# A change to a kernel

A Trainium2 kernel in Tile. Each change is traced through the code before it is run; then its result is given, and at the end why.

## The inputs

From the reference program:

~~~python
D_MODEL = 1024
BATCH = 1
SEQ = 512
DEPTH = 2
DEC_BATCH = 8
DEC_SEQ = 8
PAST_LEN = 4096
PAGE_SIZE = 128
N_AB = (DEPTH + 1) // 2
N_C = DEPTH // 2
RMS_EPS = 1e-6
LN_EPS = 1e-5
RET_HEADS = 4
RET_DK = 128
RET_DV = 128
RET_WIDTH = RET_HEADS * RET_DV
RET_CHUNK = 128
ROPE_BASE = 10000.0
GM_GROUPS = 4
GM_GROUP_DIM = 128
GM_WIDTH = GM_GROUPS * GM_GROUP_DIM
GM_CHUNK = 128
AB_SPLITS = [RET_HEADS * RET_DK, 2 * RET_HEADS * RET_DK, 2 * RET_HEADS * RET_DK + RET_WIDTH,
             2 * RET_HEADS * RET_DK + 2 * RET_WIDTH, 2 * RET_HEADS * RET_DK + 2 * RET_WIDTH + GM_WIDTH]
AB_IN = 2 * RET_HEADS * RET_DK + 2 * RET_WIDTH + 2 * GM_WIDTH
AB_OUT = RET_WIDTH + GM_WIDTH
SWA_HEADS = 16
SWA_KV_HEADS = 2
SWA_HD = 64
SWA_GROUP = SWA_HEADS // SWA_KV_HEADS
WINDOW = 128
SWA_SPLITS = [SWA_HEADS * SWA_HD, (SWA_HEADS + SWA_KV_HEADS) * SWA_HD]
SWA_IN = (SWA_HEADS + 2 * SWA_KV_HEADS) * SWA_HD
SWA_OUT = SWA_HEADS * SWA_HD
D_FF = 4 * D_MODEL
def setup_inputs(seed: int = 0) -> dict:
    key = jax.random.key(seed)
    ks = jax.random.split(key, 24)
    f32 = jnp.float32
    nrm = lambda k, shape, scale: jax.random.normal(k, shape, f32) * scale
    return {
        "x_prompt": nrm(ks[0], (BATCH, SEQ, D_MODEL), 1.0),
        "x_sample": nrm(ks[1], (DEC_BATCH, DEC_SEQ, D_MODEL), 1.0),
        "state_ret": nrm(ks[2], (N_AB, DEC_BATCH, RET_HEADS, RET_DK, RET_DV), 1.0),
        "cache_swa_k": nrm(ks[3], (N_C, DEC_BATCH, WINDOW, SWA_KV_HEADS, SWA_HD), 1.0),
        "cache_swa_v": nrm(ks[4], (N_C, DEC_BATCH, WINDOW, SWA_KV_HEADS, SWA_HD), 1.0),
        "norm_mix": 1.0 + nrm(ks[5], (DEPTH, D_MODEL), 0.05),
        "norm_mlp": 1.0 + nrm(ks[6], (DEPTH, D_MODEL), 0.05),
        "norm_final": 1.0 + nrm(ks[7], (D_MODEL,), 0.05),
        "ab_w_in": nrm(ks[8], (N_AB, D_MODEL, AB_IN), D_MODEL ** -0.5),
        "ab_w_s": nrm(ks[9], (N_AB, GM_GROUPS, GM_CHUNK, GM_CHUNK), GM_CHUNK ** -0.5),
        "ab_b_s": 1.0 + nrm(ks[10], (N_AB, GM_GROUPS, GM_CHUNK), 0.1),
        "ab_ln_g": 1.0 + nrm(ks[11], (N_AB, GM_GROUPS, GM_GROUP_DIM), 0.05),
        "ab_ln_b": nrm(ks[12], (N_AB, GM_GROUPS, GM_GROUP_DIM), 0.05),
        "ab_w_o": nrm(ks[13], (N_AB, AB_OUT, D_MODEL), AB_OUT ** -0.5),
        "swa_w_qkv": nrm(ks[14], (N_C, D_MODEL, SWA_IN), D_MODEL ** -0.5),
        "swa_b_qkv": nrm(ks[15], (N_C, SWA_IN), 0.02),
        "swa_sinks": nrm(ks[16], (N_C, SWA_HEADS), 0.5),
        "swa_w_o": nrm(ks[17], (N_C, SWA_OUT, D_MODEL), SWA_OUT ** -0.5),
        "swa_b_o": nrm(ks[18], (N_C, D_MODEL), 0.02),
        "mlp_w_up": nrm(ks[19], (DEPTH, D_MODEL, D_FF), D_MODEL ** -0.5),
        "mlp_w_down": nrm(ks[20], (DEPTH, D_FF, D_MODEL), D_FF ** -0.5),
    }
def setup_inputs(seed=0):
    import zlib
    import numpy as np
    out = dict(_drawn_inputs(seed))
    spreads = {}
    factors = {'swa_sinks': 8.0, 'swa_b_o': 4.74}
    for name, (base, spread) in spreads.items():
        noise = np.random.default_rng([zlib.crc32(name.encode()), seed]).standard_normal(out[name].shape)
        drawn = base * np.exp(spread * noise) if base else spread * noise
        out[name] = __import__('jax').numpy.asarray(drawn.astype(out[name].dtype))
    for name, factor in factors.items():
        out[name] = (out[name] * factor).astype(out[name].dtype)
    return out
~~~

## The kernel

This version passes the check below. Parts that the changes do not touch are left out, as marked.

~~~python
from contextlib import ExitStack
import numpy as np
import concourse.bacc as bacc
import concourse.bass as bass
import concourse.tile as tile
from concourse import mybir
from concourse.bass_utils import run_bass_kernel_spmd
from concourse._compat import with_exitstack
F32 = mybir.dt.float32
F32R = mybir.dt.float32r
AF = mybir.ActivationFunctionType
ALU = mybir.AluOpType
AX = mybir.AxisListType
PSUM = bass.MemoryType.PSUM
P = 128
D = 1024
KC = D // P
NP = 512
NS = 64
T = NP + NS
TH = T // 2
NB = NP // P
DB = 8
DL = 8
NH = 4
W = 128
FB = 16
PAST = 4096
SCALE_R = 128 ** -0.5
SCALE_S = 64 ** -0.5
RMS_EPS = 1e-6
# ... lines 32 to 37 stand in the diff
def consts0():
    out, where = [], {}
    def put(name, a):
        a = np.asarray(a, np.float32)
        full = np.zeros((P, a.shape[1]), np.float32)
        full[: a.shape[0]] = a
        where[name] = (sum(x.shape[1] for x in out), a.shape[1])
        out.append(full)
    inv = (10000.0 ** (-np.arange(64, dtype=np.float64) / 64)).astype(np.float32)
    pos = np.concatenate([np.arange(NP), np.tile(PAST + np.arange(DL), DB)]).astype(np.float32)
    ang = inv[:, None] * pos[None, :]
    c, s = np.cos(ang), np.sin(ang)
    rot = np.stack([np.concatenate([c, c]), np.concatenate([s, -s])])
# ... lines 51 to 53 left out
    put("dec", np.concatenate(
        [np.where(diff >= 0, pow_g(h, np.maximum(diff, 0)), 0) * sc for h in range(NH)], axis=1))
    row = [np.concatenate([pow_g(h, i + 1), np.tile(pow_g(h, np.arange(DL) + 1.0), DB)]) * sc for h in range(NH)]
    put("qdec", np.broadcast_to(np.concatenate(row), (P, NH * (P + NS))))
    put("kdec", np.stack([pow_g(h, P - 1 - i) for h in range(NH)], axis=1))
    t = np.arange(NS)
    put("kdecs", np.stack([pow_g(h, DL - 1 - t % DL) for h in range(NH)], axis=1))
    ds = t[None, :] % DL - t[:, None] % DL
    same = (t[None, :] // DL == t[:, None] // DL) & (ds >= 0)
# ... lines 63 to 66 left out
    return np.concatenate(out, axis=1), where, rot.astype(np.float32)
def consts1():
# ... lines 69 to 71 left out
    band = (rel >= 0) & (rel <= W)
    l = np.arange(P)[:, None] % DL
    w = np.arange(P)[None, :]
    cache = (W + l - w >= 0) & (W + l - w <= W)
    t = np.arange(NS)[None, :]
    parts, where, off = [], {}, 0
    new = np.concatenate([(t // DL == b) & (t % DL <= l) for b in range(DB)], axis=1)
    for name, a in (("band", band), ("cache", cache), ("new", new)):
        where[name] = (off, a.shape[1])
        off += a.shape[1]
        parts.append(np.where(a, 0.0, MINF).astype(np.float32))
    return np.concatenate(parts, axis=1), where
C0, C0W, ROT = consts0()
C1, C1W = consts1()
COL = {"mix0": 0, "mlp0": 8, "mix1": 16, "mlp1": 24, "fin": 32, "b_o": 40, "b_qkv": 48, "sink_s": 58}
NCOL = 59
@with_exitstack
def hybrid_step(ctx: ExitStack, tc: tile.TileContext, a, o):
    nc = tc.nc
    keep = ctx.enter_context(tc.tile_pool(name="keep", bufs=1))
    wp = ctx.enter_context(tc.tile_pool(name="wp", bufs=3))
    ps = ctx.enter_context(tc.tile_pool(name="ps", bufs=2, space=PSUM))
    def halves(ap):
        return ap.rearrange("p (a b) -> p a b", a=2)
    def acc_tile(name="acc"):
        t = ps.tile([P, 2, 512], F32, name=name, tag="acc", bufs=2)
# ... lines 98 to 110 stand in the diff
                            pattern=[[-1, P]], channel_multiplier=1)
    ones_d = keep.tile([P, P], F32, name="ones_d")
    nc.gpsimd.memset(ones_d, 1.0 / D)
# ... lines 114 to 120 stand in the diff
        lo = wp.tile([P, 1024], F32R, name="wlo", tag="wlo", bufs=3)
        nc.vector.tensor_tensor(out=lo, in0=raw, in1=hi.bitcast(F32), op=ALU.subtract)
        return hi, lo
    def gemm(srcs, xs):
        acc, view = acc_tile()
        n = len(xs)
        for pi, src in enumerate(srcs):
            hi, lo = piece(src)
            for kk in range(8):
                k = pi * 8 + kk
                xh, xl = xs[k]
                ws = slice(kk * P, (kk + 1) * P)
                for si, (w_, x_) in enumerate(((hi, xh), (hi, xl), (lo, xh))):
                    for hf in range(2):
                        nc.tensor.matmul(acc[:, hf, 0:TH], lhsT=w_[:, ws], rhs=x_[:, hf * TH:(hf + 1) * TH],
                                         start=(k == 0 and si == 0), stop=(k == n - 1 and si == 2))
        return view
# ... lines 138 to 152 stand in the diff
        return out
# ... lines 154 to 167 stand in the diff
                lo = keep.tile([P, T], F32R, name="xlo", tag="xlo", bufs=8)
                nc.scalar.activation(out=hi, in_=h[c], func=AF.Copy, scale=g)
                nc.vector.scalar_tensor_tensor(out=lo, in0=h[c], scalar=g, in1=hi.bitcast(F32),
# ... lines 171 to 183 stand in the diff
            nc.vector.tensor_tensor(out=hv, in0=view, in1=hv, op=ALU.add)
        else:
# ... lines 186 to 196 stand in the diff
                    hi = mp.tile([P, T], F32R, name="ahi", tag="ahi", bufs=FB)
                    lo = mp.tile([P, T], F32R, name="alo", tag="alo", bufs=FB)
                    sq = mp.tile([P, T], F32, name="asq", tag="asq")
                    nc.scalar.activation(out=hi, in_=t, func=AF.Square)
                    nc.scalar.activation(out=sq, in_=t, func=AF.Square)
                    nc.gpsimd.tensor_tensor(out=lo, in0=sq, in1=hi.bitcast(F32), op=ALU.subtract)
                    acts.append((hi, lo))
                for dc in range(KC):
                    view = gemm([w_down[fb, dc, 0], w_down[fb, dc, 1]], acts)
                    add_residual(dc, view)
                    if fb == 1:
# ... lines 208 to 225 stand in the diff
                                    in1=con("tris")[0:NS, None, :].broadcast_to([NS, NH, NS]), op=ALU.mult)
            ones_v = mp.tile([P, P], F32, name="ones_v", bufs=1)
# ... lines 228 to 239 stand in the diff
            def keep_out(k, src):
                hi = mp.tile([P, T], F32R, name="ohi", tag="w", bufs=NW)
                lo = mp.tile([P, T], F32R, name="olo", tag="w", bufs=NW)
                split(mp, src, hi, lo)
                outs[k] = (hi, lo)
            def rotary(view, out):
                t1 = mp.tile([P, T], F32, name="t1", tag="w", bufs=NW)
                t2 = mp.tile([P, T], F32, name="t2", tag="w", bufs=NW)
                nc.vector.tensor_tensor(out=halves(t1), in0=view, in1=halves(cosr), op=ALU.mult)
                nc.vector.tensor_tensor(out=halves(t2[0:64]), in0=view[64:128], in1=halves(sinr[64:128]), op=ALU.mult)
                nc.vector.tensor_tensor(out=halves(t2[64:128]), in0=view[0:64], in1=halves(sinr[0:64]), op=ALU.mult)
                nc.gpsimd.tensor_tensor(out=out, in0=t1, in1=t2, op=ALU.add)
            def to_tokens(src):
                tp, tq = m_tile("tp"), m_tile("tq")
                for n in range(NB):
                    nc.tensor.transpose(out=tp[:, n * P:(n + 1) * P], in_=src[:, n * P:(n + 1) * P], identity=ident)
                nc.tensor.transpose(out=tq[0:NS, 0:P], in_=src[:, NP:T], identity=ident)
                return tp, tq
            def retention(hd):
                gk = float(pow_g(hd, P))
# ... lines 260 to 266 stand in the diff
                kT = mp.tile([P, T], F32, name="kT", tag="w", bufs=NW)
                rotary(view, kT)
                tp, tq = to_tokens(vz)
                vt = mp.tile([P, NB, P], F32, name="vt", tag="w", bufs=NW)
                nc.scalar.copy(out=vt, in_=tp)
                vs = mp.tile([NS, P], F32, name="vs", tag="vs")
                nc.scalar.copy(out=vs, in_=tq[0:NS, 0:P])
                vm = mp.tile([NS, DB, P], F32, name="vm", bufs=1)
                nc.gpsimd.tensor_tensor(out=vm, in0=vs[:, None, :].broadcast_to([NS, DB, P]),
                                        in1=con("blk")[0:NS, :, None].broadcast_to([NS, DB, P]), op=ALU.mult)
                view = gemm([a["w_in"][hd]], xs)
                qT = mp.tile([P, T], F32, name="qT", tag="w", bufs=NW)
                rotary(view, qT)
                tp, tq = to_tokens(kT)
                kt = mp.tile([P, NB, P], F32, name="kt", tag="w", bufs=NW)
                nc.scalar.activation(out=kt, in_=tp, func=AF.Copy, scale=con("kdec")[:, hd:hd + 1])
                ks = mp.tile([NS, P], F32, name="ks", tag="ks")
                nc.scalar.activation(out=ks, in_=tq[0:NS, 0:P], func=AF.Copy, scale=con("kdecs")[0:NS, hd:hd + 1])
                qd = mp.tile([P, T], F32, name="qd", tag="w", bufs=NW)
                dec = con("qdec")[:, hd * (P + NS):(hd + 1) * (P + NS)]
                nc.gpsimd.tensor_tensor(out=qd[:, 0:NP].rearrange("p (n i) -> p n i", n=NB),
                                        in0=qT[:, 0:NP].rearrange("p (n i) -> p n i", n=NB),
                                        in1=dec[:, None, 0:P].broadcast_to([P, NB, P]), op=ALU.mult)
                nc.gpsimd.tensor_tensor(out=qd[:, NP:T], in0=qT[:, NP:T], in1=dec[:, P:P + NS], op=ALU.mult)
                view_g = gemm([a["w_in"][12 + hd]], xs)
                kv = m_tile("kv")
# ... lines 293 to 311 left out
                nc.vector.tensor_tensor(out=sds, in0=scs[0:NS, 0:NS], in1=con("decs")[0:NS, hd * NS:(hd + 1) * NS],
                                        op=ALU.mult)
                oT = mp.tile([P, T], F32, name="oT", tag="w", bufs=NW)
                op_ = m_tile("op")
                for n in range(NB):
                    s_ = slice(n * P, (n + 1) * P)
                    nc.tensor.matmul(op_[:, s_], lhsT=vt[:, n, :], rhs=sd[:, n, :], start=True, stop=(n == 0))
                    if n > 0:
                        nc.tensor.matmul(op_[:, s_], lhsT=st[:, n - 1, :], rhs=qd[:, s_], start=False, stop=True)
                nc.scalar.copy(out=oT[:, 0:NP], in_=op_)
                os_ = m_tile("os")
                nc.tensor.matmul(os_[:, 0:NS], lhsT=vs, rhs=sds, start=True, stop=False)
                for b in range(DB):
                    nc.tensor.matmul(os_[:, b * DL:(b + 1) * DL], lhsT=s0[:, b, :],
                                     rhs=qd[:, NP + b * DL:NP + (b + 1) * DL], start=False, stop=(b == DB - 1))
                nc.scalar.copy(out=oT[:, NP:T], in_=os_[:, 0:NS])
                for hf in range(2):
                    kvs = m_tile("kvs")
                    nc.tensor.matmul(kvs, lhsT=ks, rhs=vm[:, hf * 4:(hf + 1) * 4, :], start=True, stop=True)
                    nc.vector.scalar_tensor_tensor(out=s0[:, hf * 4:(hf + 1) * 4, :].rearrange("p b v -> p (b v)"),
                                                   in0=s0[:, hf * 4:(hf + 1) * 4, :].rearrange("p b v -> p (b v)"),
                                                   scalar=g8, in1=kvs, op0=ALU.mult, op1=ALU.add)
                nc.sync.dma_start(out=o["ret_s"][:, hd].rearrange("b d v -> d b v"), in_=s0)
                gz = mp.tile([P, T], F32, name="gz", tag="w", bufs=NW)
                nc.vector.tensor_tensor(out=halves(gz), in0=view_g, in1=rv, op=ALU.mult)
# ... lines 337 to 348 stand in the diff
            def gmlp(g):
                view = gemm([a["w_in"][20 + g]], xs)
                gz = mp.tile([P, T], F32, name="gvz", tag="w", bufs=NW)
                nc.vector.tensor_tensor(out=halves(gz), in0=view, in1=rv, op=ALU.mult)
                nc.scalar.activation(out=gz, in_=gz, func=AF.Gelu)
                view_u = gemm([a["w_in"][16 + g]], xs)
                tp, tq = to_tokens(gz)
                blocks = [(P, tp[:, n * P:(n + 1) * P]) for n in range(NB)] + [(NS, tq[0:NS, 0:P])]
                mv = mp.tile([P, NB + 1, 2], F32, name="mv", tag="mv")
                nc.gpsimd.memset(mv, 1.0)
                for n, (rows_, src) in enumerate(blocks):
                    bst = mp.tile([P, 6], F32, name="bst", tag="bst", bufs=4)
                    nc.vector.bn_stats(out=bst[0:rows_], in_=src)
# ... lines 362 to 368 stand in the diff
                                            scalar2=rl[0:rows_, n:n + 1], op0=ALU.subtract, op1=ALU.mult)
                gs = slice(g * P, (g + 1) * P)
                for rows_, ns_ in ((P, slice(0, NB)), (NS, slice(NB, NB + 1))):
                    k = ns_.stop - ns_.start
                    v_ = gvn[0:rows_, ns_, :]
                    nc.gpsimd.tensor_tensor(out=v_, in0=v_, in1=ln_g[0:rows_, None, gs].broadcast_to([rows_, k, P]),
                                            op=ALU.mult)
                    nc.gpsimd.tensor_tensor(out=v_, in0=v_, in1=ln_b[0:rows_, None, gs].broadcast_to([rows_, k, P]),
                                            op=ALU.add)
                nc.sync.dma_start(out=o["gm"][:, gs], in_=gvn[0:NS, NB, :])
                gu = mp.tile([P, T], F32, name="gu", tag="w", bufs=NW)
                nc.vector.tensor_tensor(out=halves(gu), in0=view_u, in1=rv, op=ALU.mult)
                nc.scalar.activation(out=gu, in_=gu, func=AF.Gelu)
                mx, mxs = m_tile("mx"), m_tile("mxs")
                for n in range(NB):
                    nc.tensor.matmul(mx[:, n * P:(n + 1) * P], lhsT=gvn[:, n, :], rhs=wst[:, g, :],
                                     start=True, stop=True)
                nc.tensor.matmul(mxs[:, 0:NS], lhsT=gvn[0:NS, NB, :], rhs=ws8[:, g, :], start=True, stop=True)
                om = mp.tile([P, T], F32, name="om", tag="w", bufs=NW)
                nc.vector.tensor_tensor(out=om[:, 0:NP].rearrange("p (n i) -> p n i", n=NB),
                                        in0=mx.rearrange("p (n i) -> p n i", n=NB),
                                        in1=b_s[:, None, gs].broadcast_to([P, NB, P]), op=ALU.add)
                nc.vector.tensor_tensor(out=om[:, NP:T].rearrange("p (b l) -> p b l", b=DB),
                                        in0=mxs[:, 0:NS].rearrange("p (b l) -> p b l", b=DB),
                                        in1=b_s[:, None, g * P:g * P + DL].broadcast_to([P, DB, DL]), op=ALU.add)
                nc.gpsimd.tensor_tensor(out=gu, in0=gu, in1=om, op=ALU.mult)
                keep_out(4 + g, gu)
            for i in range(NH):
                retention(i)
            for i in range(NH):
                gmlp(i)
            for dc in range(KC):
                view = gemm([a["w_o0"][dc]], outs)
                add_residual(dc, view)
                nxt.chunk(dc)
# ... lines 404 to 416 stand in the diff
                off, wd = C1W[name]
                return cst[:, off:off + wd]
# ... lines 419 to 438 stand in the diff
            for n in range(NB):
                nc.tensor.transpose(out=tp[:, n * P:(n + 1) * P], in_=vT[:, n * P:(n + 1) * P], identity=ident)
            nc.tensor.transpose(out=tq[0:NS, 0:P], in_=vT[:, NP:T], identity=ident)
            nc.tensor.transpose(out=tq[0:NS, P:2 * P], in_=kT[:, NP:T], identity=ident)
            nc.tensor.transpose(out=tq[:, 2 * P:3 * P], in_=kT[:, NP - P:NP], identity=ident)
            vt = mp.tile([P, NB, P], F32, name="vt1", bufs=1)
            nc.scalar.copy(out=vt, in_=tp)
            kvs = mp.tile([NS, 2, P], F32, name="kvs1", bufs=1)
            nc.vector.tensor_copy(out=kvs, in_=tq[0:NS, 0:2 * P])
            klast = mp.tile([P, P], F32, name="klast", bufs=1)
            nc.vector.tensor_copy(out=klast, in_=tq[:, 2 * P:3 * P])
            vs = kvs[:, 0, :]
# ... lines 451 to 498 stand in the diff
                for np_ in range(2):
                    tp = m_tile("tpp")
                    first = 1 if np_ == 0 else 0
                    for i in range(first, 4):
                        n, half = 2 * np_ + i // 2, i % 2
                        nc.tensor.transpose(out=tp[:, i * P:(i + 1) * P], in_=s[:, n, half * P:(half + 1) * P],
                                            identity=ident)
                    dst = pT[:, 2 * np_:2 * np_ + 2].rearrange("p n h i -> p (n h i)")
                    if np_ == 0:
                        nc.scalar.copy(out=dst[:, P:512], in_=tp[:, P:512])
                    else:
                        nc.vector.tensor_copy(out=dst, in_=tp)
                return pT
            def attend(c, q):
                ss = [attend_head(c, kv, q) for kv in range(2)]
                pts = [transpose_p(s) for s in ss]
                op_ = m_tile("op1")
                for n in range(NB):
                    for half in range(0 if n else 1, 2):
                        for kv in range(2):
                            nc.tensor.matmul(op_[kv * 64:(kv + 1) * 64, n * P:(n + 1) * P],
                                             lhsT=vt[:, n - 1 + half, kv * 64:(kv + 1) * 64],
                                             rhs=pts[kv][:, n, half, :],
                                             start=(half == 1 and n == 0) or (half == 0), stop=(half == 1),
                                             skip_group_check=True)
                hi, lo = outs[c]
                nc.scalar.copy(out=hi[:, 0:NP], in_=op_)
                nc.vector.tensor_tensor(out=lo[:, 0:NP], in0=op_, in1=hi.bitcast(F32)[:, 0:NP], op=ALU.subtract)
# ... lines 527 to 540 stand in the diff
                    spv = sp[:, 0:384].rearrange("p (b w) -> p b w", b=2)
                    nc.vector.tensor_tensor(out=s[:, :, 0:W], in0=spv[:, :, 0:W],
                                            in1=con("cache")[:, None, :].broadcast_to([P, 2, W]), op=ALU.add)
# ... lines 544 to 550 stand in the diff
                        nc.tensor.transpose(out=tp[0:NS, i * 256 + P:(i + 1) * 256], in_=s[:, i, P:192],
                                            identity=ident)
                    pT = mp.tile([P, 2, 2, P], F32, name="pTS", tag="pTS")
                    tv = tp.rearrange("p (b h i) -> p b h i", b=2, h=2)
                    nc.vector.tensor_copy(out=pT[:, :, 0, :], in_=tv[:, :, 0, :])
# ... lines 556 to 573 stand in the diff
                    nc.vector.tensor_tensor(out=lo[:, NP:T], in0=os_[:, c, :], in1=hi.bitcast(F32)[:, NP:T],
# ... lines 575 to 582 stand in the diff
            attend_samples()
            attend(*pending.pop())
            for dc in range(KC):
                view = gemm([a["w_o1"][dc]], outs)
                add_residual(dc, view, cols[:, COL["b_o"] + dc:COL["b_o"] + dc + 1])
# ... lines 588 to 612 stand in the diff
    "ret_s": (DB, NH, P, P),
    "gm": (NS, 512),
    "ck_p": (P, P),
    "cv_p": (P, P),
    "ck_s": (DB, W, P),
    "cv_s": (DB, W, P),
}
def layouts(i):
    def chunks(w):
        r, c = w.shape
        return w.reshape(r // P, P, c // P, P).transpose(2, 1, 0, 3)
    def down(w):
        return w.reshape(2, 2, 8, P, KC, P).transpose(0, 4, 1, 3, 2, 5)
    def cols(v):
        return v.reshape(-1, P).T
    x = np.concatenate([i["x_prompt"][0], i["x_sample"].reshape(NS, D)])
    wq = i["swa_w_qkv"][0]
    wq = np.concatenate([wq[:, :D].reshape(D, 2, 8, 64).transpose(0, 2, 1, 3).reshape(D, D), wq[:, D:]], axis=1)
# ... lines 631 to 634 left out
    sinks = i["swa_sinks"][0]
    out = {
# ... lines 637 to 645 left out
        "ws8": np.tile(ws[:, :DL, :DL].transpose(2, 0, 1), (DB, 1, DB)),
# ... lines 647 to 680 left out
~~~

## The check

Each version is built for the chip and then run in the instruction-level simulator with its race detector on. The run must end, and the outputs must be finite and agree with the reference within bounds. A version can fail by a data race, a semaphore race, a deadlock, NaN or inf, wrong values, a read of memory that it has not written, or a refusal by the build. The simulator fills memory that was never written with NaN and refuses most reads of bytes that still belong to an earlier tile. Tile gives a tile its slot at its first write; tiles of one tag take their slots in the order in which the code first writes them, while other ready work may be reordered; a deadlock over slots is found when the kernel is built.

## Change 1, to the kernel above

~~~diff
--- before.py
+++ after.py
@@ -32,6 +32,7 @@
 LN_EPS = 1e-5
 MINF = -1e30
 NW = 23
+NK = 8
 LOG_G = np.log1p(-np.exp2(-5.0 - np.arange(NH, dtype=np.float32))).astype(np.float32)
 def pow_g(h, e):
     return np.exp(LOG_G[h] * np.asarray(e, np.float32)).astype(np.float32)
@@ -98,13 +99,13 @@
         return t, t[:, :, 0:TH]
     def m_tile(name="m"):
         return ps.tile([P, 512], F32, name=name, tag="m", bufs=4)
+    cols = keep.tile([P, NCOL], F32, name="cols")
+    nc.scalar.dma_start(out=cols, in_=a["cols"])
     h = []
     for c in range(KC):
         t = keep.tile([P, T], F32, name=f"h{c}")
-        (nc.sync if c % 2 == 0 else nc.scalar).dma_start(out=t, in_=a["xT"][c])
+        nc.sync.dma_start(out=t, in_=a["xT"][c])
         h.append(t)
-    cols = keep.tile([P, NCOL], F32, name="cols")
-    nc.sync.dma_start(out=cols, in_=a["cols"])
     ident = keep.tile([P, P], F32, name="ident")
     nc.gpsimd.memset(ident, 0.0)
     nc.gpsimd.affine_select(out=ident, in_=ident, compare_op=ALU.not_equal, fill=1.0, base=0,
@@ -114,7 +115,7 @@
     eps_r = keep.tile([P, 1], F32, name="eps_r")
     nc.gpsimd.memset(eps_r, RMS_EPS)
     def piece(src):
-        raw = wp.tile([P, 1024], F32, name="raw", tag="raw", bufs=4)
+        raw = wp.tile([P, 1024], F32, name="raw", tag="raw", bufs=3)
         nc.sync.dma_start(out=raw, in_=src.rearrange("p k c -> p (k c)"))
         hi = wp.tile([P, 1024], F32R, name="whi", tag="whi", bufs=3)
         nc.scalar.copy(out=hi, in_=raw)
@@ -138,15 +139,20 @@
     def split(pool, src, hi, lo):
         nc.scalar.copy(out=hi, in_=src)
         nc.vector.tensor_tensor(out=lo, in0=src, in1=hi.bitcast(F32), op=ALU.subtract)
+    def mean_rsqrt(ones, sq, out):
+        ms = [m_tile("ms") for _ in range(2)]
+        for hf in range(2):
+            nc.tensor.matmul(ms[hf][:, 0:TH], lhsT=ones, rhs=sq[:, hf * TH:(hf + 1) * TH], start=True, stop=True)
+        x = keep.tile([P, T], F32, name="msx", tag="ks", bufs=NK)
+        for hf in range(2):
+            nc.scalar.copy(out=x[:, hf * TH:(hf + 1) * TH], in_=ms[hf][:, 0:TH])
+        newton_rsqrt(keep, x, [P, T], eps_r, RMS_EPS, "ks", out)
     def newton_rsqrt(pool, ms, shape, eps_col, eps, tag, out):
-        r0 = pool.tile(shape, F32, name="rs0", tag=tag + "a")
-        x = pool.tile(shape, F32, name="rsx", tag=tag + "b")
-        r0v, xv, outv = r0, x, out
-        if len(ms.shape) == 3 and len(shape) == 2:
-            r0v, xv, outv = halves(r0), halves(x), halves(out)
-        nc.scalar.activation(out=r0v, in_=ms, func=AF.Abs_reciprocal_sqrt, bias=eps_col)
-        nc.vector.tensor_scalar(out=xv, in0=ms, scalar1=eps, scalar2=None, op0=ALU.add)
-        nc.vector.tensor_tensor(out=x, in0=x, in1=r0, op=ALU.mult)
+        bufs = NK if pool is keep else 4
+        r0 = pool.tile(shape, F32, name="rs0", tag=tag, bufs=bufs)
+        x = pool.tile(shape, F32, name="rsx", tag=tag, bufs=bufs)
+        nc.scalar.activation(out=r0, in_=ms, func=AF.Abs_reciprocal_sqrt, bias=eps_col)
+        nc.vector.scalar_tensor_tensor(out=x, in0=ms, scalar=eps, in1=r0, op0=ALU.add, op1=ALU.mult)
         nc.vector.tensor_tensor(out=x, in0=x, in1=r0, op=ALU.mult)
         nc.vector.tensor_scalar(out=x, in0=x, scalar1=-0.5, scalar2=1.5, op0=ALU.mult, op1=ALU.add)
         nc.vector.tensor_tensor(out=out, in0=x, in1=r0, op=ALU.mult)
@@ -154,14 +160,18 @@
     class Norm:
         def __init__(self, gcol, prep=True):
             self.gcol, self.prep, self.xs = gcol, prep, []
-            self.ssq = keep.tile([P, T], F32, name="ssq", tag="ssq", bufs=2)
+            self.ssq = keep.tile([P, T], F32, name="ssq", tag="ks", bufs=NK)
         def chunk(self, c):
+            self.operands(c)
+            self.square(c)
+        def square(self, c):
             if c == 0:
                 nc.scalar.activation(out=self.ssq, in_=h[c], func=AF.Square)
             else:
-                sq = keep.tile([P, T], F32, name="sq", tag="sq", bufs=2)
+                sq = keep.tile([P, T], F32, name="sq", tag="ks", bufs=NK)
                 nc.scalar.activation(out=sq, in_=h[c], func=AF.Square)
                 nc.gpsimd.tensor_tensor(out=self.ssq, in0=self.ssq, in1=sq, op=ALU.add)
+        def operands(self, c):
             if self.prep:
                 g = cols[:, self.gcol + c:self.gcol + c + 1]
                 hi = keep.tile([P, T], F32R, name="xhi", tag="xhi", bufs=8)
@@ -171,13 +181,9 @@
                                                op0=ALU.mult, op1=ALU.subtract)
                 self.xs.append((hi, lo))
         def finish(self):
-            acc, view = acc_tile("ms")
-            for hf in range(2):
-                nc.tensor.matmul(acc[:, hf, 0:TH], lhsT=ones_d, rhs=self.ssq[:, hf * TH:(hf + 1) * TH],
-                                 start=True, stop=True)
-            self.rstd = keep.tile([P, T], F32, name="rstd", tag="rstd", bufs=2)
-            newton_rsqrt(keep, view, [P, T], eps_r, RMS_EPS, "rs", self.rstd)
-            return self
+            self.rstd = keep.tile([P, T], F32, name="rstd", tag="ks", bufs=NK)
+            mean_rsqrt(ones_d, self.ssq, self.rstd)
+            return halves(self.rstd)
     def add_residual(dc, view, bias=None):
         hv = halves(h[dc])
         if bias is None:
@@ -186,11 +192,12 @@
             nc.vector.scalar_tensor_tensor(out=hv, in0=view, scalar=bias, in1=hv, op0=ALU.add, op1=ALU.add)
     def mlp(norm, w_up, w_down, nxt):
         with tc.tile_pool(name="mlp", bufs=2) as mp:
-            rv = halves(norm.rstd)
+            rv = None
             for fb in range(2):
                 acts = []
                 for fc in range(FB):
                     view = gemm([w_up[fb * FB + fc]], norm.xs)
+                    rv = norm.finish() if rv is None else rv
                     t = mp.tile([P, T], F32, name="t", tag="t")
                     nc.vector.scalar_tensor_tensor(out=halves(t), in0=view, scalar=0.0, in1=rv,
                                                    op0=ALU.max, op1=ALU.mult)
@@ -208,18 +215,22 @@
                         nxt.chunk(dc)
     def mixer0(norm, nxt):
         with tc.tile_pool(name="mx0", bufs=2) as mp:
+            xs = norm.xs
+            view_v0 = gemm([a["w_in"][8]], xs)
+            for c in range(KC):
+                norm.square(c)
             cst = mp.tile([P, C0.shape[1]], F32, name="cst", bufs=1)
-            nc.scalar.dma_start(out=cst, in_=a["c0"])
+            nc.sync.dma_start(out=cst, in_=a["c0"])
             def con(name):
                 off, wd = C0W[name]
                 return cst[:, off:off + wd]
             rows = mp.tile([P, 3 * 512], F32, name="rows", bufs=1)
-            nc.scalar.dma_start(out=rows, in_=a["rows"].partition_broadcast(P))
+            nc.sync.dma_start(out=rows, in_=a["rows"].partition_broadcast(P))
             ln_g, ln_b, b_s = (rows[:, i * 512:(i + 1) * 512] for i in range(3))
             wst = mp.tile([P, NH, P], F32, name="wst", bufs=1)
-            nc.scalar.dma_start(out=wst, in_=a["wst"])
+            nc.sync.dma_start(out=wst, in_=a["wst"])
             ws8 = mp.tile([NS, NH, NS], F32, name="ws8", bufs=1)
-            nc.scalar.dma_start(out=ws8, in_=a["ws8"])
+            nc.sync.dma_start(out=ws8, in_=a["ws8"])
             nc.gpsimd.tensor_tensor(out=wst, in0=wst, in1=con("tri")[:, None, :].broadcast_to([P, NH, P]),
                                     op=ALU.mult)
             nc.gpsimd.tensor_tensor(out=ws8, in0=ws8,
@@ -228,12 +239,12 @@
             nc.gpsimd.memset(ones_v, 1.0 / P)
             eps_l = mp.tile([P, 1], F32, name="eps_l", bufs=1)
             nc.gpsimd.memset(eps_l, LN_EPS)
-            xs, rstd = norm.xs, norm.rstd
-            rv = halves(rstd)
+            rv = norm.finish()
+            rstd = norm.rstd
             cosr = mp.tile([P, T], F32, name="cosr", bufs=1)
             sinr = mp.tile([P, T], F32, name="sinr", bufs=1)
-            nc.scalar.dma_start(out=cosr, in_=a["rot"][0])
-            nc.scalar.dma_start(out=sinr, in_=a["rot"][1])
+            nc.sync.dma_start(out=cosr, in_=a["rot"][0])
+            nc.sync.dma_start(out=sinr, in_=a["rot"][1])
             nc.vector.tensor_tensor(out=cosr, in0=cosr, in1=rstd, op=ALU.mult)
             nc.vector.tensor_tensor(out=sinr, in0=sinr, in1=rstd, op=ALU.mult)
             outs = [None] * KC
@@ -260,7 +271,7 @@
                 g8 = float(pow_g(hd, DL))
                 s0 = mp.tile([P, DB, P], F32, name="s0", tag="s0")
                 nc.sync.dma_start(out=s0, in_=a["s0"][hd])
-                view = gemm([a["w_in"][8 + hd]], xs)
+                view = gemm([a["w_in"][8 + hd]], xs) if hd else view_v0
                 vz = mp.tile([P, T], F32, name="vz", tag="w", bufs=NW)
                 nc.vector.tensor_tensor(out=halves(vz), in0=view, in1=rv, op=ALU.mult)
                 view = gemm([a["w_in"][4 + hd]], xs)
@@ -337,12 +348,8 @@
                 nc.scalar.activation(out=gz, in_=gz, func=AF.Silu)
                 osq = mp.tile([P, T], F32, name="osq", tag="w", bufs=NW)
                 nc.scalar.activation(out=osq, in_=oT, func=AF.Square)
-                acc, mv = acc_tile("mso")
-                for hf in range(2):
-                    nc.tensor.matmul(acc[:, hf, 0:TH], lhsT=ones_v, rhs=osq[:, hf * TH:(hf + 1) * TH],
-                                     start=True, stop=True)
                 ro = mp.tile([P, T], F32, name="ro", tag="w", bufs=NW)
-                newton_rsqrt(keep, mv, [P, T], eps_r, RMS_EPS, "rs", ro)
+                mean_rsqrt(ones_v, osq, ro)
                 nc.gpsimd.tensor_tensor(out=gz, in0=gz, in1=oT, op=ALU.mult)
                 nc.vector.tensor_tensor(out=gz, in0=gz, in1=ro, op=ALU.mult)
                 keep_out(hd, gz)
@@ -362,7 +369,7 @@
                     nc.vector.bn_aggr(out=mv[0:rows_, n, :], in_=bst[0:rows_])
                 var = mv[:, :, 1]
                 rl = mp.tile([P, NB + 1], F32, name="rl", tag="rl")
-                newton_rsqrt(mp, var, [P, NB + 1], eps_l, LN_EPS, "rl", rl)
+                newton_rsqrt(mp, var, [P, NB + 1], eps_l, LN_EPS, "rlt", rl)
                 gvn = mp.tile([P, NB + 1, P], F32, name="gvn", tag="gvn")
                 for n, (rows_, src) in enumerate(blocks):
                     nc.vector.tensor_scalar(out=gvn[0:rows_, n, :], in0=src, scalar1=mv[0:rows_, n, 0:1],
@@ -404,13 +411,9 @@
     def mixer1(norm, nxt):
         with tc.tile_pool(name="mx1", bufs=2) as mp:
             cst = mp.tile([P, C1.shape[1]], F32, name="cst1", bufs=1)
-            nc.scalar.dma_start(out=cst, in_=a["c1"])
+            nc.sync.dma_start(out=cst, in_=a["c1"])
             sinks = mp.tile([P, 16], F32, name="sinks", bufs=1)
-            nc.scalar.dma_start(out=sinks, in_=a["sinks"].partition_broadcast(P))
-            ck = mp.tile([P, DB, W], F32, name="ck", bufs=1)
-            nc.scalar.dma_start(out=ck, in_=a["ckT"])
-            cv = mp.tile([P, DB, P], F32, name="cv", bufs=1)
-            nc.scalar.dma_start(out=cv, in_=a["cache_v"].rearrange("b w c -> w b c"))
+            nc.sync.dma_start(out=sinks, in_=a["sinks"].partition_broadcast(P))
             nc.sync.dma_start(out=o["ck_s"][:, 0:W - DL, :], in_=a["cache_k"][:, DL:W, :])
             nc.sync.dma_start(out=o["cv_s"][:, 0:W - DL, :], in_=a["cache_v"][:, DL:W, :])
             def con(name):
@@ -419,20 +422,33 @@
             bq = cols[:, COL["b_qkv"]:COL["b_qkv"] + 10]
             bq8 = mp.tile([P, KC], F32, name="bq8", bufs=1)
             nc.vector.tensor_scalar(out=bq8, in0=bq[:, 0:KC], scalar1=SCALE_S, scalar2=None, op0=ALU.mult)
-            xs, rstd = norm.xs, norm.rstd
-            rv = halves(rstd)
+            xs = norm.xs
             def project(j, scale, bias, out=None, samp=None):
                 view = gemm([a["w_qkv"][j]], xs)
+                if j == KC:
+                    norm.rv = norm.finish()
+                rv = norm.rv
                 z = mp.tile([P, T], F32, name="z", tag="z")
                 nc.vector.tensor_tensor(out=halves(z), in0=view, in1=rv, op=ALU.mult)
                 if samp is None:
                     nc.scalar.activation(out=out, in_=z, func=AF.Identity, bias=bias, scale=scale)
                 else:
-                    nc.scalar.activation(out=out, in_=z[:, 0:NP], func=AF.Identity, bias=bias, scale=scale)
                     nc.scalar.activation(out=samp, in_=z[:, NP:T].rearrange("p (b l) -> p b l", b=DB),
                                          func=AF.Identity, bias=bias, scale=scale)
+                    nc.scalar.activation(out=z[:, 0:NP], in_=z[:, 0:NP], func=AF.Identity, bias=bias, scale=scale)
+                return z[:, 0:NP]
             kT = mp.tile([P, T], F32, name="kT1", bufs=1)
             project(8, 1.0, bq[:, 8:9], kT)
+            kst = [[mp.tile([P, NP], F32R, name=f"k{part}{kv}", bufs=1) for part in "hl"] for kv in range(2)]
+            for kv in range(2):
+                kr = slice(kv * 64, (kv + 1) * 64)
+                for half in range(2):
+                    ds_ = slice(half * 64, (half + 1) * 64)
+                    nc.scalar.copy(out=kst[kv][0][ds_], in_=kT[kr, 0:NP])
+                own = kst[kv][0].bitcast(F32)
+                for half in range(2):
+                    ds_ = slice(half * 64, (half + 1) * 64)
+                    nc.vector.tensor_tensor(out=kst[kv][1][ds_], in0=kT[kr, 0:NP], in1=own[kr], op=ALU.subtract)
             vT = mp.tile([P, T], F32, name="vT1", tag="z")
             project(9, 1.0, bq[:, 9:10], vT)
             tp, tq = m_tile("tp1"), m_tile("tq1")
@@ -451,48 +467,52 @@
             nc.sync.dma_start(out=o["ck_p"], in_=klast)
             nc.sync.dma_start(out=o["cv_p"], in_=vt[:, NB - 1, :])
             for b in range(DB):
-                nc.scalar.dma_start(out=o["ck_s"][b, W - DL:W, :], in_=kvs[b * DL:(b + 1) * DL, 1, :])
-                nc.scalar.dma_start(out=o["cv_s"][b, W - DL:W, :], in_=kvs[b * DL:(b + 1) * DL, 0, :])
+                nc.sync.dma_start(out=o["ck_s"][b, W - DL:W, :], in_=kvs[b * DL:(b + 1) * DL, 1, :])
+                nc.sync.dma_start(out=o["cv_s"][b, W - DL:W, :], in_=kvs[b * DL:(b + 1) * DL, 0, :])
             qs = mp.tile([P, DB, KC, DL], F32, name="qs", bufs=1)
             outs = [(mp.tile([P, T], F32R, name="ohi", tag="ohi", bufs=KC),
                      mp.tile([P, T], F32R, name="olo", tag="olo", bufs=KC)) for _ in range(KC)]
-            def softmax(s, cnt, width, sink, tag):
-                m = mp.tile([P, cnt], F32, name="smax", tag=tag + "m")
-                nc.vector.tensor_reduce(out=m, in_=s, axis=AX.X, op=ALU.max)
-                nm = mp.tile([P, cnt], F32, name="nmax", tag=tag + "n")
-                nc.vector.tensor_scalar(out=nm, in0=m, scalar1=sink, scalar2=-1.0, op0=ALU.max, op1=ALU.mult)
-                den = mp.tile([P, cnt], F32, name="den", tag=tag + "d")
-                for n in range(cnt):
-                    nc.scalar.activation(out=s[:, n, :], in_=s[:, n, :], func=AF.Exp, bias=nm[:, n:n + 1],
+            def softmax(s, m, cuts, sink, tag, eng):
+                cnt = len(cuts)
+                nm = mp.tile([P, cnt], F32, name="nmax", tag=tag + "n", bufs=3)
+                nc.vector.tensor_scalar(out=nm, in0=m, scalar1=-1.0, scalar2=None, op0=ALU.mult)
+                den = mp.tile([P, cnt], F32, name="den", tag=tag + "d", bufs=3)
+                for n, cut in enumerate(cuts):
+                    nc.scalar.activation(out=s[:, n, cut:], in_=s[:, n, cut:], func=AF.Exp, bias=nm[:, n:n + 1],
                                          accum_out=den[:, n:n + 1])
-                es = mp.tile([P, cnt], F32, name="es", tag=tag + "e")
+                es = mp.tile([P, cnt], F32, name="es", tag=tag + "e", bufs=3)
                 nc.scalar.activation(out=es, in_=nm, func=AF.Exp, bias=sink)
                 nc.vector.tensor_tensor(out=den, in0=den, in1=es, op=ALU.add)
                 nc.vector.reciprocal(out=den, in_=den)
-                for n in range(cnt):
-                    nc.vector.tensor_scalar(out=s[:, n, :], in0=s[:, n, :], scalar1=den[:, n:n + 1], scalar2=None,
-                                            op0=ALU.mult)
+                lo = 0
+                while lo < cnt:
+                    hi = lo + 1
+                    while hi < cnt and cuts[hi] == cuts[lo]:
+                        hi += 1
+                    v_ = s[:, lo:hi, cuts[lo]:]
+                    eng.tensor_tensor(out=v_, in0=v_, in1=den[:, lo:hi, None].broadcast_to(list(v_.shape)), op=ALU.mult)
+                    lo = hi
             def attend_head(c, kv, q):
-                rs = slice(kv * 64, (kv + 1) * 64)
-                s = mp.tile([P, NB, 2 * P], F32, name="s", tag="s", bufs=2)
+                hd = kv * 8 + c
+                sink = sinks[:, hd:hd + 1]
+                s = mp.tile([P, NB, 2 * P], F32, name="s", tag="s", bufs=3)
+                m = mp.tile([P, NB], F32, name="smax", tag="smm", bufs=3)
                 for np_ in range(2):
                     sp = m_tile("sp")
                     for i in range(2):
                         n = 2 * np_ + i
                         lo = max(0, n - 1) * P
                         wd = P if n == 0 else 2 * P
-                        nc.tensor.matmul(sp[:, i * 256 + 256 - wd:(i + 1) * 256], lhsT=q[rs, n * P:(n + 1) * P],
-                                         rhs=kT[rs, lo:lo + wd], start=True, stop=True)
-                    if np_ == 0:
-                        nc.gpsimd.memset(s[:, 0, 0:P], MINF)
-                        nc.vector.tensor_tensor(out=s[:, 0, P:2 * P], in0=sp[:, P:2 * P], in1=con("band")[:, P:2 * P],
-                                                op=ALU.add)
-                        nc.vector.tensor_tensor(out=s[:, 1, :], in0=sp[:, 256:512], in1=con("band"), op=ALU.add)
-                    else:
-                        nc.vector.tensor_tensor(out=s[:, 2:4, :], in0=sp.rearrange("p (n j) -> p n j", n=2),
-                                                in1=con("band")[:, None, :].broadcast_to([P, 2, 256]), op=ALU.add)
-                hd = kv * 8 + c
-                softmax(s, NB, 2 * P, sinks[:, hd:hd + 1], "sm")
+                        for part in range(2):
+                            nc.tensor.matmul(sp[:, i * 256 + 256 - wd:(i + 1) * 256], lhsT=q[kv][:, n * P:(n + 1) * P],
+                                             rhs=kst[kv][part][:, lo:lo + wd], start=(part == 0), stop=(part == 1))
+                    for i in range(2):
+                        n = 2 * np_ + i
+                        cut = P if n == 0 else 0
+                        nc.vector.tensor_tensor_reduce(out=s[:, n, cut:], in0=sp[:, i * 256 + cut:(i + 1) * 256],
+                                                       in1=con("band")[:, cut:], scale=1.0, scalar=sink,
+                                                       op0=ALU.add, op1=ALU.max, accum_out=m[:, n:n + 1])
+                softmax(s, m, [P if n == 0 else 0 for n in range(NB)], sink, "sm", nc.gpsimd)
                 return s
             def transpose_p(s):
                 pT = mp.tile([P, NB, 2, P], F32, name="pT", tag="pT", bufs=2)
@@ -527,14 +547,20 @@
             def attend_samples():
                 os_ = mp.tile([P, KC, NS], F32, name="osamp", bufs=1)
                 for bp in range(4):
-                    s = mp.tile([P, 2, 192], F32, name="sS", tag="s", bufs=2)
+                    ck = mp.tile([P, 2, W], F32, name="ck", tag="ck")
+                    nc.sync.dma_start(out=ck, in_=a["ckT"][:, 2 * bp:2 * bp + 2])
+                    cv = mp.tile([P, 2, P], F32, name="cv", tag="cv")
+                    nc.sync.dma_start(out=cv, in_=a["cache_v"][2 * bp:2 * bp + 2].rearrange("b w c -> w b c"))
+                    s = mp.tile([P, 2, 192], F32, name="sS", tag="s", bufs=3)
+                    m = mp.tile([P, 2], F32, name="smaxS", tag="smmS")
+                    sink = cols[:, COL["sink_s"]:COL["sink_s"] + 1]
                     sp = m_tile("spS")
                     for i in range(2):
                         b = 2 * bp + i
                         for kv in range(2):
                             rs = slice(kv * 64, (kv + 1) * 64)
                             q = qs[rs, b].rearrange("p g l -> p (g l)")
-                            nc.tensor.matmul(sp[rs, i * 192:i * 192 + W], lhsT=q, rhs=ck[rs, b, :],
+                            nc.tensor.matmul(sp[rs, i * 192:i * 192 + W], lhsT=q, rhs=ck[rs, i, :],
                                              start=True, stop=True, skip_group_check=True)
                             nc.tensor.matmul(sp[rs, i * 192 + W:(i + 1) * 192], lhsT=q, rhs=kT[rs, NP:T],
                                              start=True, stop=True, skip_group_check=True)
@@ -544,7 +570,9 @@
                     nc.vector.tensor_tensor(out=s[:, :, W:192], in0=spv[:, :, W:192],
                                             in1=con("new")[:, bp * 128:(bp + 1) * 128].rearrange(
                                                 "p (b t) -> p b t", b=2), op=ALU.add)
-                    softmax(s, 2, 192, cols[:, COL["sink_s"]:COL["sink_s"] + 1], "sS")
+                    nc.vector.tensor_reduce(out=m, in_=s, axis=AX.X, op=ALU.max)
+                    nc.vector.tensor_scalar(out=m, in0=m, scalar1=sink, scalar2=None, op0=ALU.max)
+                    softmax(s, m, [0, 0], sink, "sS", nc.gpsimd)
                     tp = m_tile("tpS")
                     for i in range(2):
                         nc.tensor.transpose(out=tp[:, i * 256:i * 256 + P], in_=s[:, i, 0:P], identity=ident)
@@ -556,18 +584,16 @@
                     nc.scalar.copy(out=pT[0:NS, :, 1, :], in_=tv[0:NS, :, 1, :])
                     op_ = m_tile("opS")
                     for i in range(2):
-                        b = 2 * bp + i
-                        nc.tensor.matmul(op_[:, i * P:(i + 1) * P], lhsT=cv[:, b, :], rhs=pT[:, i, 0, :],
-                                         start=True, stop=False)
-                        nc.tensor.matmul(op_[:, i * P:(i + 1) * P], lhsT=vs, rhs=pT[0:NS, i, 1, :],
-                                         start=False, stop=True)
-                    for kv in range(2):
-                        rs = slice(kv * 64, (kv + 1) * 64)
-                        for i in range(2):
-                            b = 2 * bp + i
-                            nc.vector.tensor_copy(
-                                out=os_[rs, :, b * DL:(b + 1) * DL],
-                                in_=op_[rs, i * P + kv * 64:i * P + (kv + 1) * 64].rearrange("p (g l) -> p g l", g=KC))
+                        for part in range(2):
+                            for kv in range(2):
+                                rs = slice(kv * 64, (kv + 1) * 64)
+                                nc.tensor.matmul(op_[rs, i * 64:(i + 1) * 64],
+                                                 lhsT=vs[:, rs] if part else cv[:, i, rs],
+                                                 rhs=pT[0:NS, i, 1, rs] if part else pT[:, i, 0, rs],
+                                                 start=(part == 0), stop=(part == 1), skip_group_check=True)
+                    nc.vector.tensor_copy(
+                        out=os_[:, :, bp * 16:(bp + 1) * 16].rearrange("p g (b l) -> p b g l", b=2),
+                        in_=op_[:, 0:P].rearrange("p (b g l) -> p b g l", b=2, g=KC))
                 for c in range(KC):
                     hi, lo = outs[c]
                     nc.scalar.copy(out=hi[:, NP:T], in_=os_[:, c, :])
@@ -575,8 +601,12 @@
                                             op=ALU.subtract)
             pending = []
             for c in range(KC):
-                q = mp.tile([P, NP], F32, name="q", tag="q", bufs=3)
-                project(c, SCALE_S, bq8[:, c:c + 1], q, qs[:, :, c, :])
+                qf = project(c, SCALE_S, bq8[:, c:c + 1], None, qs[:, :, c, :])
+                q = [mp.tile([P, NP], F32R, name=f"q{kv}", tag=f"q{kv}", bufs=2) for kv in range(2)]
+                for kv in range(2):
+                    rs, other = slice(kv * 64, (kv + 1) * 64), slice(64 - kv * 64, 128 - kv * 64)
+                    nc.scalar.copy(out=q[kv][rs], in_=qf[rs])
+                    nc.gpsimd.tensor_tensor(out=q[kv][other], in0=qf[rs], in1=q[kv].bitcast(F32)[rs], op=ALU.subtract)
                 if pending:
                     attend(*pending.pop())
                 pending.append((c, q))
@@ -588,25 +618,21 @@
                 nxt.chunk(dc)
     n_mix0 = Norm(COL["mix0"])
     for c in range(KC):
-        n_mix0.chunk(c)
-    n_mix0.finish()
+        n_mix0.operands(c)
     n_mlp0 = Norm(COL["mlp0"])
     mixer0(n_mix0, n_mlp0)
-    n_mlp0.finish()
     n_mix1 = Norm(COL["mix1"])
     mlp(n_mlp0, a["w_up0"], a["w_dn0"], n_mix1)
-    n_mix1.finish()
     n_mlp1 = Norm(COL["mlp1"])
     mixer1(n_mix1, n_mlp1)
-    n_mlp1.finish()
     n_fin = Norm(COL["fin"], prep=False)
     mlp(n_mlp1, a["w_up1"], a["w_dn1"], n_fin)
     n_fin.finish()
     for c in range(KC):
-        y = keep.tile([P, T], F32, name="y", tag="sq", bufs=2)
+        y = keep.tile([P, T], F32, name="y", tag="ks", bufs=NK)
         nc.vector.scalar_tensor_tensor(out=y, in0=h[c], scalar=cols[:, COL["fin"] + c:COL["fin"] + c + 1],
                                        in1=n_fin.rstd, op0=ALU.mult, op1=ALU.mult)
-        (nc.sync if c % 2 == 0 else nc.scalar).dma_start(out=o["yT"][c], in_=y)
+        nc.sync.dma_start(out=o["yT"][c], in_=y)
 OUTS = {
     "yT": (KC, P, T),
     "ret_p": (NH, P, P),
~~~

### Trace

1. The diff, hunk by hunk.
- `NK = 8`, the size of a shared tag `ks` in pool `keep`.
- `cols` is loaded first on the scalar queue; all `h` loads move to sync. `raw` goes from 4 to 3 slots.
- `mean_rsqrt` is new: two `m` banks instead of one `acc` pair, then an SBUF copy `msx`. `newton_rsqrt` takes one tag, with `bufs`, and fuses add and multiply.
- `Norm` is cut into `operands` and `square`; `finish` returns the halved `rstd`. `ssq`, `sq`, `rstd` and `y` move to `ks`.
- `mlp`, `mixer0` and `mixer1` call `finish` after their first gemm. Constant loads move to sync.
- Retention uses `mean_rsqrt`; gmlp uses tag `rlt`.
- `mixer1`: `ck` and `cv` become per-pair tiles, `kst` and `q` become F32R hi/lo operands, and scores use `tensor_tensor_reduce`.
- `softmax` takes a maximum, `cuts` and an engine. `s` has 3 slots. The sample output matmuls are cut by kv. The main sequence loses its early `finish` calls.

2. Who writes `rstd` before its reads? In `mixer0`, `view_v0 = gemm([a["w_in"][8]], xs)` needs only `operands`, which the main loop has run for all eight chunks. Then `square(c)` for c = 0..7 writes `ssq`, `rv = norm.finish()` writes `rstd`, and only then come `cosr` and `vz`. Both squares and operands read `h` before any `add_residual`. In `mlp`, `rv = norm.finish() if rv is None else rv` runs after the first gemm and before the first use. In `mixer1`, the first call is `project(8, ...)` and `KC` is 8, so `norm.rv` is set there; j = 9 and 0..7 read it later. The final `n_fin.finish()` precedes `y`. All reads have a writer.

3. Can `ks` run out? In `mixer0` the first writes are ssq, seven sq, msx, rs0, rsx, rstd. Each sq dies at its add, ssq at the two matmuls, msx and rs0 and rsx at the last newton lines. Live at the worst: ssq, msx, rs0, rsx and rstd, that is 5. Each of four retentions then takes msx, rs0 and rsx beside the live rstd: 4. At the end, `n_mlp0.ssq` and sq stand, after the last read of rstd: 2.
   Would a strict ring break, with 12 tiles passing the live rstd? Tile allocates slots from a free pool, and the `w` tag shows the same pattern: 16 long-lived `outs` tiles sit among 23 while others pass. So 8 slots suffice. The `ks` tag inside `mp` belongs to another pool, with its own slots.

4. PSUM. `acc` is 2 slots of 2 banks and `m` is 4 of 1, which is 8 banks. In `mixer0`, `view_v0` keeps one acc slot; the next gemm, `4 + hd`, takes the second; `vz` releases the first before the third gemm, `w_in[hd]`, needs a slot. `vz` waits on `rv`, whose `ms` tiles are `m` tiles, so `finish` never waits for acc. In retention the two `ms` tiles come after `kvs`, whose readers precede. `view_g` no longer shares acc with a mean tile. No cycle.

5. Newton arithmetic: x = (ms+eps)·r0, then ·r0, then 1.5−0.5x, then ·r0. This equals the removed sequence. For gmlp, `var` is [P,5] with step 2 and `rlt` has 4 slots for two tiles per call. `x` in `mean_rsqrt` is written in both halves, 0..287 and 288..575, before it is read whole.

6. Does `kst` hold what the matmul needs? For kv = 1, `kr` is 64..127. The copies write rounded k to partitions 0..63 and 64..127 of `kst[1][0]`. Then `own[kr]` and `kT[kr, 0:NP]` start in the same quadrant, and their difference goes to both halves of `kst[1][1]`. For `q`, `[rs]` has the rounded query and `[other]` the remainder. Contraction over 128 partitions against part 0 gives (qh+ql)·kh, and part 1 adds (qh+ql)·kl. All four terms are present. Every byte of `q0`, `q1` and the four `kst` tiles is written, each under dtype F32R.

7. Is the GpSimd subtraction legal? It reads `qf[rs]` and `q[kv].bitcast(F32)[rs]`, both SBUF and both from one start partition, and writes 64 partitions at the other half. `qf` is `z[:, 0:NP]`, not PSUM. The Trainium skill says that each core works on its native 16 partitions for `tensor_tensor`, but states no rule that refuses a 64-partition offset of the output. This stays a modest risk. The `softmax` product on GpSimd has `s` and `den` in SBUF.

8. `project` in place: `samp` reads `z[:, NP:T]`, then `z[:, 0:NP]` is overwritten by its own activation, on disjoint columns. `z` has 2 slots; z of j = 9 and `vT` hold both, z is released first, so c = 0 proceeds. `q0` and `q1` need the current c and the pending c−1: 2 slots each. At c = 2, attend(0) was already issued at c = 1, so its slot comes free.

9. Scores. np_ = 0, i = 0: wd = 128, columns 128..255 are written, and `cut` = 128 reads exactly those. i = 1 writes and reads 256..511. np_ = 1 writes all 512. Each group is start at part 0 and stop at part 1, so a later start in the bank clears bits only of finished sums.
   The reduce takes one PSUM tensor, one SBUF mask, and `sink` as the initial maximum; `m` gets columns 0..3, one each. The form of that builder call cannot be settled from the printed lines; the operands themselves meet the one-PSUM-input rule.

10. Is the removed memset missed? `s[:, 0, 0:P]` is now unwritten. Exp uses `s[:, n, cut:]`; the product runs over groups [0:1, 128:] and [1:4, 0:]. `transpose_p` has `first = 1` for np_ = 0 and copies `dst[:, P:512]`. `attend` uses `range(0 if n else 1, 2)`, so block 0 half 0 is never read. This closes. The maximum already includes `sink`, so `es` = exp(sink − m) is unchanged.

11. Samples. bp = 3 loads batches 6 and 7; `ck[rs, i, :]` and `cv[:, i, rs]` index 0 and 1. The output is `op_[rs, i*64:(i+1)*64]`, columns (g,l), and `op_[:, 0:P]` is read as (b g l) into `os_[:, :, 48:64]`. Shapes are [128,2,8,8] on both sides, and each kv half keeps its own value rows.
   The order part 0 kv 0, part 0 kv 1, part 1 kv 0, part 1 kv 1 opens two groups in one bank. `rs` 0..63 and 64..127 are different quadrants, and the PSUM page of the Trainium skill says that groups in different quadrants of one bank are independent. i = 1 starts after i = 0 stops. All bytes of `op_[:, 0:128]` are written.

12. SBUF space, largest in `mixer1`, per partition with 32-byte rounding.
    - keep: h 18432, cols 256, ident and ones_d 1024, eps 32, ks 18432, xhi and xlo 36864: 75040.
    - wp: 9 × 4096 = 36864.
    - mx1: cst 3584, sinks and bq8 96, z 4608, kT 2304, kst 8192, vt 2048, kvs 1024, klast 512, qs 2048, ohi and olo 36864, s 12288, pT 8192, pTS 4096, osamp 2048, ck and cv 4096, q 8192: 100192. Small softmax tiles: 23 × 32 = 736.
    
    The total is 212832 against 208 KiB = 212992. It fits, by 160 bytes. In `mixer0` the raw cut lowers the total, and the old six keep tags (2+2+2+1+1 tiles) equal the 8 `ks` slots.

13. Queue moves. All loads on sync follow program order: a `ck` load of bp = 2 waits for the reads of bp = 0, which precede it. The `ck_s` row stores write W−8..W and the bulk copies 0..W−8, so they are disjoint in DRAM. No wait points forward.

14. Weighing. No certain fault was met. Remaining risks are the tight space total, the builder's form of `tensor_tensor_reduce`, and the GpSimd partition offset. The riskiest new access is the unwritten `s[:, 0, 0:P]`, closed by `for i in range(first, 4)` together with the cuts. The forecast is that the version passes.

Verdict before the run: it passes the check (chance of passing: 77 in 100).

### Result

The version passed the check.

## Why change 1 passed

A near version deadlocked:

~~~text
DeadlockException: Deadlock detected!
Tile mv_2017 (needed by I-2018, InstMemset from kernel.py::365) is waiting for a slot of tag 'mv' (without tag= or offset=, a tile's tag is its name) of pool 'mx0' (bufs=2); all of that tag's slots are held by mv_1669, mv_1843.
Tile rl_1686 (needed by I-1693, InstTensorTensor from kernel.py::158) is waiting for a slot of tag 'rl' (without tag= or offset=, a tile's tag is its name) of pool 'mx0' (bufs=2); all of that tag's slots are held by rs0_1687, rsx_1688.
[cut]
~~~

From that version to this one:

~~~diff
--- before.py
+++ after.py
@@ -149,5 +149,5 @@
         newton_rsqrt(keep, x, [P, T], eps_r, RMS_EPS, "ks", out)
     def newton_rsqrt(pool, ms, shape, eps_col, eps, tag, out):
-        bufs = NK if pool is keep else 2
+        bufs = NK if pool is keep else 4
         r0 = pool.tile(shape, F32, name="rs0", tag=tag, bufs=bufs)
         x = pool.tile(shape, F32, name="rsx", tag=tag, bufs=bufs)
@@ -370,5 +370,5 @@
                 var = mv[:, :, 1]
                 rl = mp.tile([P, NB + 1], F32, name="rl", tag="rl")
-                newton_rsqrt(mp, var, [P, NB + 1], eps_l, LN_EPS, "rl", rl)
+                newton_rsqrt(mp, var, [P, NB + 1], eps_l, LN_EPS, "rlt", rl)
                 gvn = mp.tile([P, NB + 1, P], F32, name="gvn", tag="gvn")
                 for n, (rows_, src) in enumerate(blocks):
~~~

The weakest place is slots in `newton_rsqrt` as gmlp calls it. `rs0` and `rsx` are written first and are both read by the last line, `nc.vector.tensor_tensor(out=out, in0=x, in1=r0, op=ALU.mult)`, which is also the first write of `rl`. Three tiles are therefore live at once.

In the near version all three had tag `rl` with two slots. The message names this: `rl_1686`, needed by I-1693, InstTensorTensor, waits for a slot, while `rs0_1687` and `rsx_1688` hold both. They can be freed only after that very instruction. The waiting `mv_2017` is likely a consequence: `gvn` needs `rl`, so `mv` is not released.

Here `newton_rsqrt(mp, var, [P, NB + 1], eps_l, LN_EPS, "rlt", rl)` gives the temporaries their own tag, and `rl` keeps its own. `else 4` leaves room for two calls; the separate tag with two slots was not run, but by the code it already breaks this cycle.

The kernel before the change used `tag + "a"` and `tag + "b"`, which kept the three apart. In the `ks` tag `rstd` does share with its temporaries, but `NK = 8` covers them. The deciding rule, a slot at the first write, is the stated rule of Tile, and the message confirms it.

The trace in hindsight. The forecast was right. Step 5 decided it, in one clause: "`rlt` has 4 slots for two tiles per call". It did not ask where the output `rl` gets its slot while both temporaries are live; step 3 did count that output, for `rstd` in `ks`.

Step 12 is false where it says "old six keep tags": they are five, `ssq`, `sq`, `rstd`, `rsa` and `rsb`, and its own 2+2+2+1+1 has five terms. Its sum of 212832 bytes recounts.

Step 3's "that is 5" is an overcount: by the code `ssq` is last read by the matmuls that the `msx` copies wait for, and `msx` by the fused line before `rstd` is written, so those five are never all live. The error is on the safe side.

Step 13's "All loads on sync follow program order" is a guess, as ready work may be reordered.

The pass settles, for build and simulator, the space, the `tensor_tensor_reduce` form of step 9 and the partition offset of step 7. A chip run was not made.

To carry over. When a change merges temporaries and outputs of a helper into one tag, count the output as live together with the temporaries that its first write reads, and compare that count with the tag's slots.
